# A change to a kernel

A Trainium2 kernel in raw Bass. Each change is traced through the code before it is run; then its result is given, and at the end why.

## The inputs

From the reference program:

~~~python
D_MODEL = 1024
BATCH = 1
SEQ = 1024
DEPTH = 1
EPS = 1e-6
CONV_DIM = 512
CONV_WIDTH = 31
NSA_HEADS = 8
NSA_KV_HEADS = 2
HEAD_DIM = 64
NSA_GROUP = NSA_HEADS // NSA_KV_HEADS
NSA_Q_DIM = NSA_HEADS * HEAD_DIM
NSA_KV_DIM = NSA_KV_HEADS * HEAD_DIM
CMP_LEN = 32
CMP_STRIDE = 16
CMP_HIDDEN = 128
SEL_BLOCK = 64
SEL_TOPK = 16
WINDOW = 512
Q_BLOCK = 128
FORCE_SCORE = 1e4
LRU_DIM = 512
LRU_HEADS = 8
LRU_BLOCK = LRU_DIM // LRU_HEADS
LRU_CONV_WIDTH = 4
LRU_C = 8.0
FFN_DIM = ((-(-8 * D_MODEL // 3)) + 255) // 256 * 256
IN_SIZES = [2 * CONV_DIM, NSA_Q_DIM, 6 * NSA_KV_DIM, 3 * NSA_HEADS, LRU_DIM, LRU_DIM]
IN_DIM = sum(IN_SIZES)
IN_SPLITS = [int(v) for v in np.cumsum(IN_SIZES)[:-1]]
N_BRANCH = 3
kernel_name = "hybrid_conv_nsa_rglru_adaln"
~~~

The reference program's inputs, by name, type and shape:

~~~text
x: float32 [1, 1024, 1024]
c: float32 [1, 1024]
w_mod: float32 [1, 1024, 6144]
b_mod: float32 [1, 6144]
norm_mix: float32 [1, 1024]
norm_ffn: float32 [1, 1024]
w_in: float32 [1, 1024, 3352]
conv_w_dw: float32 [1, 31, 512]
conv_b_dw: float32 [1, 512]
conv_ln_g: float32 [1, 512]
conv_ln_b: float32 [1, 512]
conv_w_out: float32 [1, 512, 1024]
nsa_pe_k: float32 [1, 32, 64]
nsa_w_ck1: float32 [1, 2048, 128]
nsa_w_ck2: float32 [1, 128, 64]
nsa_pe_v: float32 [1, 32, 64]
nsa_w_cv1: float32 [1, 2048, 128]
nsa_w_cv2: float32 [1, 128, 64]
nsa_w_out: float32 [1, 512, 1024]
lru_w_conv: float32 [1, 4, 512]
lru_b_conv: float32 [1, 512]
lru_w_a: float32 [1, 8, 64, 64]
lru_b_a: float32 [1, 512]
lru_w_x: float32 [1, 8, 64, 64]
lru_b_x: float32 [1, 512]
lru_lam: float32 [1, 512]
lru_w_out: float32 [1, 512, 1024]
w_merge: float32 [1, 1024, 3072]
b_merge: float32 [1, 3072]
w_out: float32 [1, 1024, 1024]
w_ffn_in: float32 [1, 1024, 5632]
w_ffn_out: float32 [1, 2816, 1024]
final_norm: float32 [1024]
~~~

## The kernel

This version passes the check below. Parts that the changes do not touch are left out, as marked.

~~~python
from contextlib import ExitStack
import numpy as np
import concourse.bass as bass
from concourse import mybir
F32 = mybir.dt.float32
F32R = mybir.dt.float32r
ALU = mybir.AluOpType
ACT = mybir.ActivationFunctionType
AX = mybir.AxisListType
P = 128
S = 1024
D = 1024
KT = D // P
TT = S // P
HW = 512
EPS = 1e-6
CONV = 512
CC = CONV // P
TAPS = 31
LTAPS = 4
HD = 64
HEADS = 8
CMP_LEN, CMP_STRIDE = 32, 16
NCMP = (S - CMP_LEN) // CMP_STRIDE + 1
WIN = 512
FFN = 2816
FP = FFN // (2 * P)
NEG = -1e30
SLOPES = [2.0 ** (-8.0 * (h + 1) / HEADS) for h in range(HEADS)]
ROWS = {}
# ... lines 31 to 36 left out
NROWS = _n
LX, LG, QQ, KS_, KW_ = 0, 4, 8, 12, 13
KC_, VC_, VS_, VW_, GA_ = 0, 1, 2, 3, 4
NUX = 14
FIRST = 11
LOOPED = 4
KB = 1024
def build(nc, t, out):
    ctx = ExitStack()
    with ctx:
        base = 16512
        def at(name, shape, dt, kb):
            return nc.alloc_sbuf_tensor_at(name, shape, dt, offset=base + int(kb * KB))
        def sem(name):
            return ctx.enter_context(nc.semaphore(name))
        PS = ctx.enter_context(nc.psum_tensor("PS", [P, 8, HW], F32))
        HH = at("HH", [P, KT, S], F32R, 0)
        HL = at("HL", [P, KT, S], F32R, 32)
        CV = at("CV", [P, CC + 1, S], F32, 64)
        UX = at("UX", [P, NUX, S], F32, 84)
        WR = at("WR", [P, KT, P], F32, 158)
        WH = at("WH", [P, 2, KT, P], F32R, 162)
        WL = at("WL", [P, 2, KT, P], F32R, 170)
        X = at("X", [P, TT, D], F32, 84)
        WM = at("WM", [P, 4, 2 * D], F32, 116)
        ACC0 = at("ACC0", [P, 2 * D], F32, 196)
        HT = at("HT", [P, 2, HW], F32, 190)
        STK = at("STK", [P, 3, P], F32, 194)
        JUNK = at("JUNK", [P, D], F32, 64)
        MP = at("MP", [P, 2, D], F32, 178)
        ACC = at("ACC", [P, D], F32, 186)
        W1 = at("W1", [P, CMP_LEN, P], F32, 64)
        ST = at("ST", [P, CMP_LEN, HD], F32, 104)
        HID = at("HID", [P, 2, HD], F32, 112)
        W2 = at("W2", [P, 2, HD], F32, 112.5)
        PEROW = at("PEROW", [P, 2, P], F32, 113)
        V = at("V", [P, TT, 2, P], F32, 140)
        GT = at("GT", [P, TT, 3 * HEADS], F32, 148)
        KC = at("KC", [P, HD], F32, 148.75)
        VC = at("VC", [P, P], F32, 149)
        BC = at("BC", [P, TT, NCMP], F32, 149.5)
        BS = at("BS", [P, S], F32, 151.5)
        BW = at("BW", [P, WIN + P], F32, 155.5)
        PB = at("PB", [P, 2, 1728], F32, 178)
        QS = at("QS", [P, S], F32, 191.5)
        OT = at("OT", [P, 2, P], F32, 195.5)
        PT = at("PT", [P, 2, 4, P], F32, 196.5)
        SG = at("SG", [P, 2, HW], F32, 112)
        GM = at("GM", [P, S], F32, 80)
        WB = at("WB", [P, 2, CC, P], F32, 148)
        YT = at("YT", [P, HW], F32, 156)
        MA = at("MA", [P, 4, S], F32, 132)
        MB = at("MB", [P, 4, S], F32, 178)
        XR = at("XR", [P, S], F32, 152)
        RA = at("RA", [P, S], F32, 194)
        RI = at("RI", [P, S], F32, 198)
        SQ = at("SQ", [P, CC, HW], F32, 194)
        RS = at("RS", [P, 2, HW], F32, 152)
        DG = at("DG", [P, KT, P], F32, 152)
        G1B = at("G1B", [P, D], F32, 196)
        G2B = at("G2B", [P, D], F32, 200)
        WOR = at("WOR", [P, 2, 4, HW], F32, 116)
        WOH = [at("WOH0", [P, KT, HW], F32R, 84), at("WOH1", [P, KT, HW], F32R, 132)]
        WOL = [at("WOL0", [P, KT, HW], F32R, 100), at("WOL1", [P, KT, HW], F32R, 180)]
        X1 = at("X1", [P, TT, D], F32, 148)
        XN = at("XN", [P, 4, D], F32, 64)
# ... lines 103 to 107 left out
        WFR = at("WFR", [P, 2, D], F32, 100)
        WFH = at("WFH", [P, 2, D], F32R, 108)
        WFL = at("WFL", [P, 2, D], F32R, 132)
        FH = at("FH", [P, 2, S], F32R, 140)
        FL = at("FL", [P, 2, S], F32R, 180)
        SA = at("SA", [P, 2, HW], F32, 188)
        FT = at("FT", [P, 2, HW], F32, 192)
        FNB = at("FNB", [P, D], F32, 64)
        CO = 204.0
        IDENT = at("IDENT", [P, P], F32, CO)
        ONES = at("ONES", [P, P], F32, CO + 0.5)
        COLS = at("COLS", [P, NROWS], F32, CO + 1.0)
        CW = at("CW", [P, CC, TAPS], F32, CO + 1.5)
        LCW = at("LCW", [P, CC, LTAPS], F32, CO + 2.0)
        MODC = at("MODC", [P, 48], F32, CO + 2.0625)
        SM = at("SM", [P, 128], F32, CO + 2.25)
        WAX = at("WAX", [P, 2, P], F32, CO + 2.78125)
        def sm(a, n):
            return SM[:, a:a + n]
        SSQ, RSTD, RTMP = sm(0, 8), sm(8, 8), sm(16, 8)
        GSC, GSH = sm(24, 8), sm(32, 8)
        SPT = [sm(40 + 4 * i, 4) for i in range(6)]
        SP8, NSP8 = sm(64, 4), sm(68, 4)
        ROWOK = sm(72, 1)
        CB = sm(73, 4)
        SLOPE, NSLOPE, QSC = sm(77, 2), sm(98, 2), sm(79, 1)
        NM = [sm(80, 3), sm(83, 3)]
        DEN = [sm(86, 3), sm(89, 3)]
        RR = [sm(92, 3), sm(95, 3)]
        GSC2, GSH2 = sm(100, 8), sm(108, 8)
        def col(name, i=0, n=1):
            a = ROWS[name][0] + i
            return COLS[:, a:a + n]
# ... lines 141 to 147 left out
            def __init__(s, n):
                s.square, s.recip, s.rstd = sem(n + "_square"), sem(n + "_recip"), sem(n + "_rstd")
                s.xhat, s.turned, s.plain = sem(n + "_xhat"), sem(n + "_turned"), sem(n + "_plain")
                s.hi, s.ready = sem(n + "_hi"), sem(n + "_ready")
        f1, f2, f3 = FormSems("h1"), FormSems("h2"), FormSems("final")
        class RingSems:
            def __init__(s, n):
                s.loaded = [sem(n + "_loaded0"), sem(n + "_loaded1")]
                s.hi, s.lo, s.mm, s.out = sem(n + "_hi"), sem(n + "_lo"), sem(n + "_mm"), sem(n + "_out")
        r1, r3 = RingSems("in"), RingSems("ffn")
        mp_loaded = [sem("mp_loaded0"), sem("mp_loaded1")]
        mp_used, mod_mm, modc_done = sem("mp_used"), sem("mod_mm"), sem("modc_done")
        vt_turned, v_ready = sem("vt_turned"), sem("v_ready")
        w1_loaded, w2_loaded = [sem("w1_loaded_k"), sem("w1_loaded_v")], sem("w2_loaded")
        pe_turned, st_ready, cmp_mm, hid_ready, cmp2_mm, kvc_ready = (
            sem("cmp_" + n) for n in ("pe_turned", "st", "mm", "hid", "mm2", "ready"))
        att_q, att_qsc, att_sc, att_mx, att_ex, att_tg, att_ev, att_pg, att_oo = (
            sem("att_" + n) for n in ("q", "qsc", "sc", "mx", "ex", "tg", "ev", "pg", "oo"))
        att_step, gated, glu_done, conv_steps = sem("att_step"), sem("gated"), sem("glu_done"), sem("conv_steps")
        lam_abs, lam_exp = sem("lam_abs"), sem("lam_exp")
        lru_x, lru_r, lru_rr, lru_i, lru_ab, lru_v, lru_sq, lru_gelu, y_lru_ready = (
            sem("lru_" + n) for n in ("x", "r", "rr", "i", "ab", "v", "sq", "gelu", "y"))
        ln_sum, ln_cent, ln_sq, ln_var, ln_rec, ln_rstd, ln_norm, y_conv_ready = (
# ... lines 171 to 182 left out
        def products(pe, bank, w, wl, slot, half, r, a=0, e=3 * KT):
            for n in range(a, e):
                wt, h = ((w, HH), (w, HL), (wl, HH))[n // KT]
                k = n % KT
                last = pe.matmul(PS[:, bank, :], wt[:, slot, k, :], h[:, k, half * HW:(half + 1) * HW],
                                 start=(n == 0), stop=(n == 3 * KT - 1))
            if e == 3 * KT:
                last.then_inc(r.mm, 1)
        def gate(eng, s, value):
            eng.wait_ge(s, value)
            eng.sem_inc(gated, 1)
        class Chain:
            def __init__(c, eng, s, base=0):
                c.eng, c.s, c.base, c.n = eng, s, base, 0
            def link(c, ins):
                c.n += 1
                ins.then_inc(c.s, 1)
                c.eng.wait_ge(c.s, c.base + c.n)
        STEPS = [(qi, g) for qi in reversed(range(TT)) for g in range(2)]
        NST = len(STEPS)
        def tiles(qi):
            lo = max(0, qi - WIN // P)
            return [(0, k, P * k) for k in range(qi + 1)] + \
                   [(1, k, S + P * (k - lo)) for k in range(lo, qi + 1)] + [(2, 0, S + WIN + P)]
        NGR = [-(-len(tiles(qi)) // 4) for qi, g in STEPS]
        GI, TI, OI = [], [], {}
# ... lines 209 to 219 left out
        BESIDE = [(1 + u // 2, 12 * (u % 2), 12 * (u % 2) + 12) for u in range(12)] + [(7, 6 * v, 6 * v + 6) for v in range(4)]
        ENDS = {u: h for u, (h, a, e) in enumerate(BESIDE) if e == 3 * KT}
        LINKS = 5 * NST + 2 + 2
        TAPS_AT = {u: n for u, n in zip(range(7, NST), (4, 4, 4, 4, 3, 3, 3, 3, 3))}
# ... lines 224 to 229 left out
        KV = 2 * CONV + HEADS * HD
        LCOL = KV + 6 * P + 3 * HEADS
        CHUNKS = [(KV, KC_), (KV + P, VC_), (KV + 3 * P, VS_), (KV + 5 * P, VW_), (KV + 6 * P, GA_), (KV + 2 * P, KS_),
                  (KV + 4 * P, KW_)] + [(None, QQ + j) for j in range(4)]
        LANDS = [16 * (i + 1) + 16 * max(0, i - 6) for i in range(FIRST)]
        EXTRA = 16 * 4
        block = ctx.enter_context(nc.Block())
        @block.sync
        def _(sp):
            for name, (a, n) in ROWS.items():
                src = t[name] if name == "c" else t[name][0:1, :]
                sp.dma_start(STK[a:a + n, 0, :], src.rearrange("a (r p) -> (a r) p", p=P)).then_inc(stack_loaded, 16)
            for c in range(CC):
                sp.dma_start(STK[TAPS * c:TAPS * (c + 1), 1, :], t["conv_w_dw"][0, :, c * P:(c + 1) * P]).then_inc(stack_loaded, 16)
# ... lines 244 to 250 left out
            def load_first(i):
                c0, u = CHUNKS[i]
                if i:
                    sp.wait_ge(r1.lo, i)
                if c0 is None:
                    for g in range(2):
                        a = 2 * CONV + g * 4 * HD + (u - QQ) * HD
                        sp.dma_start(WR[:, :, g * HD:(g + 1) * HD], w_in[:, :, a:a + HD]).then_inc(r1.loaded[0], 16)
                else:
                    sp.dma_start(WR[:], w_in[:, :, c0:c0 + P]).then_inc(r1.loaded[0], 16)
            def load_mod(m):
                for k in range(KT):
                    if m or k >= 2:
                        sp.wait_ge(mp_used, KT * m + k - 1)
                    sp.dma_start(MP[:, k % 2, :], w_mod[k, :, (m + 2) * D:(m + 3) * D]).then_inc(mp_loaded[k % 2], 16)
            def load_w1(a):
                for g in range(2):
                    sp.dma_start(W1[g * HD:(g + 1) * HD, :, :],
                                 t[f"nsa_w_c{'kv'[a]}1"][0].rearrange("(l d) n -> d l n", d=HD)).then_inc(w1_loaded[a], 16)
            for i in range(FIRST):
                load_first(i)
                if i % 2 and i < 8:
                    load_mod(i // 2)
                if i == 3:
                    sp.wait_ge(f1.square, TT)
                    load_w1(0)
                    sp.wait_ge(f1.turned, 16)
                    for a, kv in enumerate("kv"):
                        sp.dma_start(W2[:, a, :], t[f"nsa_w_c{kv}2"][0]).then_inc(w2_loaded, 16)
                        for g in range(2):
                            sp.dma_start(PEROW[0:CMP_LEN, a, g * HD:(g + 1) * HD], t[f"nsa_pe_{kv}"][0]).then_inc(w2_loaded, 16)
                if i == 8:
                    sp.wait_ge(cmp_mm, 1)
                    load_w1(1)
            with sp.Fori(0, 4) as j:
                for q, c0 in enumerate((0, CONV, LCOL, LCOL + CONV)):
                    sp.wait_ge(r1.lo, LOOPED * j + FIRST + q)
# ... lines 288 to 291 left out
            def load_gate_chunk(br, c, s_):
                gate(sp, r1.lo, 2 * c + (8 * br + s_ + 27))
                sp.dma_start(WR[:], wm[:, :, bass.ds(c * P + (s_ * 4 * P + (1, 2, 0)[br] * D), P)]).then_inc(r1.loaded[0], 16)
            def load_output_chunk(br, c, s_, first=False):
                if not first:
                    gate(sp, y_mm, 2 * c + (8 * br + s_ - 1))
                cols = bass.ds(c * P + s_ * 4 * P, P)
                if br == 0:
                    for g in range(2):
                        sp.dma_start(WB[g * HD:(g + 1) * HD, s_], wg[g, :, :, cols]).then_inc(wb_loaded[s_], 16)
                else:
                    sp.dma_start(WB[:, s_], wy[br][:, :, cols]).then_inc(wb_loaded[s_], 16)
            def load_merge(br, c):
                for s_ in range(2):
                    load_gate_chunk(br, c, s_)
                    load_output_chunk(br, c, s_)
            def load_wax(c, first=False):
                if first:
                    sp.wait_ge(const_zero, 2)
                else:
                    sp.wait_ge(lru_i, c)
                for a, w in enumerate((t["lru_w_a"], t["lru_w_x"])):
                    for i in range(2):
                        src = w[0, bass.ds(2 * c + i, 1)].rearrange("a i j -> (a i) j")
                        sp.dma_start(WAX[i * HD:(i + 1) * HD, a, i * HD:(i + 1) * HD], src).then_inc(wax_loaded, 16)
            load_wax(0, True)
            load_gate_chunk(0, 0, 0)
# ... lines 319 to 331 left out
            def load_wo(q):
                sp.dma_start(WOR[:, q % 2], wo[:, 4 * (q % 2):4 * (q % 2) + 4, (q // 2) * HW:(q // 2 + 1) * HW]).then_inc(wo_loaded[q % 2], 16)
# ... lines 334 to 347 left out
            def load_ffn(m, first):
                for q in range(4):
                    if not (first and q < 2):
                        gate(sp, r3.lo, 4 * m + q - 1)
                    sp.dma_start(WR3[:, q % 2], wfi[:, :, bass.ds((2 * m + q // 2) * P + (q % 2) * FFN, P)]).then_inc(r3.loaded[q % 2], 16)
                    if q == 1:
                        if first:
                            sp.wait_ge(wo_mm, TT)
                        else:
                            sp.wait_ge(wf_lo, m)
                        sp.dma_start(WFR[:], wfo[bass.ds(m, 1), :, :, :].rearrange("a p f n -> p (a f) n")).then_inc(wf_loaded, 16)
# ... lines 359 to 369 left out
        def _(pool):
            pool.memset(IDENT[:], 0.0).then_inc(const_zero, 1)
            pool.memset(WAX[:], 0.0).then_inc(const_zero, 1)
            pool.memset(ONES[:], 1.0).then_inc(const_set, 1)
# ... lines 374 to 377 left out
            for g in range(2):
                pool.wait_ge(const_set, 6 + g)
                pool.memset(QSC[g * HD:(g + 1) * HD, :], HD ** -0.5 / SLOPES[4 * g]).then_inc(const_set, 1)
            pool.wait_ge(const_set, 8)
            pool.wait_ge(const_zero, 2)
# ... lines 383 to 398 left out
            def lo(i, slot):
                pool.wait_ge(r1.hi, i + 1)
                pool.tensor_tensor(WL[:, slot], WR[:], WH[:, slot].bitcast(F32), ALU.subtract).then_inc(r1.lo, 1)
# ... lines 402 to 405 left out
            def lo3(i, slot):
                pool.wait_ge(r3.hi, i + 1)
                pool.tensor_tensor(WL3[:, slot], WR3[:, slot], WH3[:, slot].bitcast(F32), ALU.subtract).then_inc(r3.lo, 1)
            def scale(m):
                pool.wait_ge(wf_loaded, 16 * m + 16)
                pool.tensor_tensor(WFR[:], WFR[:], G2B[:].unsqueeze(1).to_broadcast([P, 2, D]), ALU.mult).then_inc(wf_scaled, 1)
# ... lines 412 to 432 left out
        def _(act):
            def stats(src, f, half, junk, waits):
                for i in range(4 * half, 4 * half + 4):
                    waits(i)
                    if i:
                        act.wait_ge(f.square, i)
                    act.activation(junk[:], src[:, i, :], ACT.Square, accum_out=SSQ[:, i:i + 1]).then_inc(f.square, 1)
                act.wait_ge(f.recip, half + 1)
                act.activation(RSTD[:, 4 * half:4 * half + 4], RTMP[:, 4 * half:4 * half + 4], ACT.Sqrt).then_inc(f.rstd, 1)
            def form(f, half, scale, shift, ht):
                for b in range(8 * half, 8 * half + 8):
                    k = b % KT
                    act.wait_ge(f.turned, b + 1)
                    if b >= 2:
                        act.wait_ge(f.ready, b - 1)
                    act.activation(ht[:, b % 2, :], PS[:, 4 + b % 4, :], ACT.Identity,
                                   bias=shift[:, k:k + 1], scale=scale[:, k:k + 1]).then_inc(f.plain, 1)
            for half in range(2):
                stats(X, f1, half, JUNK, lambda i: act.wait_ge(x_loaded[i // 2], 16))
# ... lines 452 to 454 left out
            def hi(i, slot, loaded):
                act.wait_ge(r1.loaded[0], loaded)
                act.activation(WH[:, slot], WR[:], ACT.Copy).then_inc(r1.hi, 1)
            def put(i, dst, bank, func=ACT.Copy):
                for half in range(2):
                    act.wait_ge(r1.mm, 2 * i + 1 + half)
                    act.activation(dst[:, half * HW:(half + 1) * HW], PS[:, bank + half, :], func).then_inc(r1.out, 1)
            hi(0, 0, LANDS[0])
            hi(1, 1, LANDS[1])
            ch = Chain(act, act_step)
            def hidden(a):
                act.wait_ge(cmp_mm, a + 1)
                ch.link(act.activation(CB[:, 2 * a:2 * a + 2], PS[:, 6:8, HD - 1], ACT.Copy))
                if a:
                    act.wait_ge(cmp2_mm, 1)
                for g in range(2):
                    act.activation(HID[:, g, 0:NCMP], PS[:, 6 + g, 0:NCMP], ACT.Gelu_apprx_tanh,
                                   bias=CB[:, 2 * a + g:2 * a + g + 1]).then_inc(hid_ready, 1)
            for i in range(FIRST):
                put(i, UX[:, CHUNKS[i][1], :], 2 * (i % 2))
                hi(i + 2, i % 2, LANDS[i + 2] if i + 2 < FIRST else 16 * (i + 3) + EXTRA)
                if i == 5:
                    for b in range(4):
                        act.wait_ge(vt_turned, b + 1)
                        act.activation(V[:, 4 * (b % 2):4 * (b % 2) + 4, b // 2, :], PS[:, 4 + b, :].rearrange("p (t f) -> p t f", t=4),
                                       ACT.Copy).then_inc(v_ready, 1)
                    act.wait_ge(vt_turned, 5)
                    logits = PS[:, 4, 0:TT * 3 * HEADS].rearrange("p (a b) -> p a b", b=3)
                    gates = GT[:].rearrange("p t (h b) -> p (t h) b", b=3)
                    act.activation(gates[:, :, 0:2], logits[:, :, 1:3], ACT.Sigmoid).then_inc(v_ready, 1)
                    act.activation(gates[:, :, 2:3], logits[:, :, 0:1], ACT.Sigmoid).then_inc(v_ready, 1)
                    hidden(0)
                if i == 6:
                    act.wait_ge(cmp2_mm, 1)
                    act.activation(KC[:, 0:NCMP], PS[:, 5, 0:NCMP], ACT.Copy).then_inc(kvc_ready, 1)
                if i == 9:
                    hidden(1)
            act.wait_ge(cmp2_mm, 2)
            act.activation(VC[0:NCMP, :], PS[0:NCMP, 5, 0:P], ACT.Copy).then_inc(kvc_ready, 1)
            act.wait_ge(r1.out, 2 * FIRST)
            act.wait_ge(const_set, 10)
            act.activation(QS[:], UX[:, QQ, :], ACT.Copy, scale=QSC).then_inc(att_q, 1)
            act.wait_ge(att_q, 1)
            with act.Fori(0, 4) as j:
                def exps(u):
                    qi, g = STEPS[u]
                    b, K, Kw = u % 2, P * (qi + 1), P * (min(qi, WIN // P) + 1)
                    act.wait_ge(att_mx, NST * j + u + 1)
                    for n, (a, e) in enumerate(((0, K), (S, S + Kw), (S + WIN + P, S + WIN + P + NCMP))):
                        act.activation(PB[:, b, a:e], PB[:, b, a:e], ACT.Exp, bias=NM[b][:, n:n + 1], scale=SLOPE[:, g:g + 1],
                                       accum_out=DEN[b][:, n:n + 1]).then_inc(att_ex, 1)
                def evac(u):
                    qi, g = STEPS[u]
                    n = len(tiles(qi))
                    for k in range(NGR[u]):
                        m = min(4, n - 4 * k)
                        if GI[u][k] >= 2:
                            act.wait_ge(att_pg, ng * j + GI[u][k] - 1)
                        act.wait_ge(att_tg, nt * j + TI[u][k] + 1)
                        act.activation(PT[:, GI[u][k] % 2, 0:m, :], PS[:, 4 + TI[u][k] % 2, 0:m * P].rearrange("p (a b) -> p a b", b=P),
                                       ACT.Copy).then_inc(att_ev, 1)
                def put_o(u):
                    qi = STEPS[u][0]
                    gate(act, att_tg, nt * j + OI[u] + 1)
                    act.activation(UX[:, bass.ds(j + QQ, 1), qi * P:(qi + 1) * P], PS[:, 4 + OI[u] % 2, 0:P], ACT.Copy).then_inc(att_ev, 1)
                def put_half(h):
                    q, half = h // 2, h % 2
                    if q == 1 and half == 0:
                        act.wait_ge(glu_done, 2 * j + 1)
                    if q == 3 and half == 0:
                        act.wait_ge(glu_done, 2 * j + 3)
                    cols = slice(half * HW, (half + 1) * HW)
                    dst = (CV[:, bass.ds(j + 1, 1), cols], SG[:, half, :], UX[:, bass.ds(j + LX, 1), cols], UX[:, bass.ds(j + LG, 1), cols])[q]
                    gate(act, r1.mm, 8 * j + (2 * FIRST + h + 1))
                    act.activation(dst, PS[:, 7, :], ACT.Sigmoid if q == 1 else ACT.Copy).then_inc(r1.out, 1)
                    if half:
                        hi(None, (FIRST + q) % 2, 64 * j + (16 * (FIRST + q + 3) + EXTRA))
# ... lines 532 to 542 left out
                put_o(NST - 1)
                act.activation(QSC, QSC, ACT.Copy, scale=SLOPES[0] / SLOPES[1]).then_inc(att_qsc, 1)
                act.wait_ge(att_sc, NST * j + NST)
                gate(act, att_qsc, j + 1)
                act.activation(QS[:], UX[:, bass.ds(j + QQ + 1, 1), :], ACT.Copy, scale=QSC).then_inc(att_q, 1)
                act.wait_ge(att_q, j + 2)
            def sig(br, c, s_, first=False):
                e = 2 * c + (8 * br + s_)
                name_at = (1, 2, 0)[br] * KT + 4 * s_ + ROWS["b_merge"][0]
                bias = COLS[:, bass.ds(c + name_at, 1)]
                for half in range(2):
                    if not first:
                        act.wait_ge(y_used, 2 * e + half - 1)
                    gate(act, r1.mm, 2 * e + (54 + half + 1))
                    act.activation(GM[:, half * HW:(half + 1) * HW], PS[:, 2 * ((27 + s_) % 2) + half, :], ACT.Sigmoid,
                                   bias=bias).then_inc(r1.out, 1)
                if not (br == 2 and isinstance(c, int) and c == 3):
                    hi(None, (27 + s_) % 2, 16 * e + (16 * 30 + EXTRA))
            act.wait_ge(lam_abs, 1)
            act.activation(SPT[2], SPT[1], ACT.Exp, scale=-1.0).then_inc(lam_exp, 1)
            def lru(c, first=False):
                sig(0, c, 0, first)
                gate(act, lru_r, c + 1)
                ba, bx = ROWS["lru_b_a"][0], ROWS["lru_b_x"][0]
                act.activation(RA[:], PS[:, 6:8, :], ACT.Sigmoid, bias=COLS[:, bass.ds(c + ba, 1)]).then_inc(lru_rr, 1)
                gate(act, lru_i, c + 1)
                act.activation(RI[:], PS[:, 6:8, :], ACT.Sigmoid, bias=COLS[:, bass.ds(c + bx, 1)]).then_inc(lru_ab, 1)
                x0 = UX[:, bass.ds(c + LX, 1), :]
                act.activation(x0, RA[:], ACT.Tanh, scale=SP8[:, bass.ds(c, 1)]).then_inc(lru_ab, 1)
                gate(act, lru_ab, 3 * c + 2)
                act.activation(RA[:], RA[:], ACT.Exp, scale=NSP8[:, bass.ds(c, 1)]).then_inc(lru_ab, 1)
                lg = UX[:, bass.ds(c + LG, 1), :]
                act.activation(lg, lg, ACT.Gelu_apprx_tanh).then_inc(lru_gelu, 1)
                gate(act, lru_v, c + 1)
                act.activation(x0, x0, ACT.Sqrt).then_inc(lru_sq, 1)
# ... lines 578 to 600 left out
            def wo_hi_part(q):
                act.wait_ge(wo_scaled, q + 1)
                act.activation(WOH[q // 2][:, 4 * (q % 2):4 * (q % 2) + 4, :], WOR[:, q % 2], ACT.Copy).then_inc(wo_hi, 1)
            sig(2, 0, 0)
            sig(2, 0, 1)
# ... lines 606 to 614 left out
            for k in range(KT):
                m = (MA, MB)[k // 4][:, k % 4, :]
                act.activation(HH[:, k, :], m, ACT.Copy).then_inc(m_hi, 1)
            act.wait_ge(m_ready, KT)
            wo_hi_part(2)
            wo_hi_part(3)
            def ffn_hi(slot, loaded, mm=None):
                act.wait_ge(r3.loaded[slot], loaded)
                if mm is not None:
                    act.wait_ge(r3.mm, mm)
                act.activation(WH3[:, slot], WR3[:, slot], ACT.Copy).then_inc(r3.hi, 1)
            for half in range(2):
                stats(X1, f2, half, JUNK2, lambda i: act.wait_ge(x1_done, TT + i + 1))
# ... lines 628 to 631 left out
            def ffn(m, first, last):
                for fi in range(2):
# ... lines 634 to 642 left out
                    if not first:
                        act.wait_ge(o_mm, 16 * m)
                    act.activation(FH[:, fi, :], FT[:].rearrange("p a b -> p (a b)"), ACT.Copy).then_inc(f_hi, 1)
                    if fi == 0:
                        act.wait_ge(wf_scaled, m + 1)
                        act.activation(WFH[:], WFR[:], ACT.Copy).then_inc(wf_hi, 1)
            ffn(0, True, False)
            with act.Fori(1, FP - 1) as m:
# ... lines 651 to 655 left out
        def _(pe):
# ... lines 657 to 659 left out
            pe.transpose(PS[:, 1, 0:CC * TAPS], STK[0:CC * TAPS, 1, :], IDENT[0:CC * TAPS, 0:CC * TAPS])
            pe.transpose(PS[:, 2, 0:CC * LTAPS], STK[0:CC * LTAPS, 2, :], IDENT[0:CC * LTAPS, 0:CC * LTAPS]).then_inc(stack_t, 1)
            def turn(src, f, half, at0, blocks=range(KT)):
                pe.wait_ge(f.xhat, 4 * half + 4)
                for b in (8 * half + k for k in blocks):
                    k = b % KT
                    if b >= 4:
                        pe.wait_ge(f.plain, b - 3)
                    for i in range(4):
                        last = pe.transpose(PS[:, 4 + b % 4, i * P:(i + 1) * P], src[:, at0 + i, k * P:(k + 1) * P], IDENT[:])
                    last.then_inc(f.turned, 1)
# ... lines 671 to 673 left out
            last.then_inc(mod0_mm, 1)
            turn(X, f1, 0, 0)
            turn(X, f1, 1, 4)
            pe.wait_ge(f1.ready, 16)
            pe.wait_ge(cols_ready, 1)
            def compress_in(a):
                pe.wait_ge(w2_loaded, 16 * 6)
                pe.wait_ge(v_ready, 4)
                if a:
                    pe.wait_ge(kvc_ready, 1)
                    pe.wait_ge(hid_ready, 2)
                pe.transpose(PS[:, 5, 0:CMP_LEN], PEROW[0:CMP_LEN, a, :], IDENT[0:CMP_LEN, 0:CMP_LEN]).then_inc(pe_turned, 1)
                pe.wait_ge(w1_loaded[a], 32)
                pe.wait_ge(st_ready, 3 * a + 3)
                for g in range(2):
                    rows = slice(g * HD, (g + 1) * HD)
                    for l in range(CMP_LEN):
                        last = pe.matmul(PS[:, 6 + g, 0:HD], W1[rows, l, :], ST[rows, l, :], start=(l == 0), stop=(l == CMP_LEN - 1))
                last.then_inc(cmp_mm, 1)
            def compress_out(a):
                pe.wait_ge(hid_ready, 2 * a + 2)
                for g in range(2):
                    if a == 0:
                        last = pe.matmul(PS[g * HD:(g + 1) * HD, 5, 0:NCMP], W2[:, 0, :], HID[:, g, 0:NCMP], start=True, stop=True)
                    else:
                        last = pe.matmul(PS[0:NCMP, 5, g * HD:(g + 1) * HD], HID[:, g, 0:NCMP], W2[:, 1, :], start=True, stop=True)
                last.then_inc(cmp2_mm, 1)
            for i in range(FIRST):
# ... lines 702 to 714 left out
                if i == 5:
# ... lines 716 to 721 left out
                        last.then_inc(vt_turned, 1)
                    n = 3 * HEADS
                    pe.wait_ge(v_ready, 1)
                    for tok in range(TT):
                        last = pe.transpose(PS[:, 4, tok * n:(tok + 1) * n], UX[0:n, GA_, tok * P:(tok + 1) * P], IDENT[0:n, 0:n])
                    last.then_inc(vt_turned, 1)
                    compress_in(0)
                if i == 6:
                    compress_out(0)
                if i == 9:
                    compress_in(1)
            compress_out(1)
            pe.wait_ge(kvc_ready, 2)
            pe.wait_ge(r1.out, 2 * FIRST)
            pe.wait_ge(modc_done, 4)
            pe.wait_ge(table_made, 7)
            with pe.Fori(0, 4) as j:
                def scores(u):
# ... lines 740 to 748 left out
                    for b, (a, e) in enumerate(((K - Kw, K - Kw + min(Kw, HW)), (K - Kw + HW, K))):
                        if e > a:
                            pe.matmul(PS[:, 2 + b, 0:e - a], q, UX[rows, KW_, a:e], start=True, stop=True)
                    pe.matmul(PS[:, 3, P:P + NCMP], q, KC[rows, 0:NCMP], start=True, stop=True).then_inc(att_sc, 1)
                def beside(h, a, e):
                    q, half = h // 2, h % 2
                    if a == 0:
                        pe.wait_ge(r1.out, 8 * j + (2 * FIRST + h))
                        pe.wait_ge(r1.lo, LOOPED * j + (FIRST + q + 1))
                    products(pe, 7, WH, WL, (FIRST + q) % 2, half, r1, a, e)
                def turn_p(u, k):
                    qi, g = STEPS[u]
                    if TI[u][k] >= 2:
                        gate(pe, att_ev, nt * j + TI[u][k] - 1)
                    for i, (br, kt, a) in enumerate(tiles(qi)[4 * k:4 * k + 4]):
                        m = NCMP if br == 2 else P
                        last = pe.transpose(PS[0:m, 4 + TI[u][k] % 2, i * P:(i + 1) * P], PB[:, u % 2, a:a + m], IDENT[:])
                    last.then_inc(att_tg, 1)
                def turn_o(u):
                    pe.wait_ge(att_ev, nt * j + OI[u] - 1)
                    pe.wait_ge(att_oo, NST * j + u + 1)
                    pe.transpose(PS[:, 4 + OI[u] % 2, 0:P], OT[:, STEPS[u][0] % 2, :], IDENT[:]).then_inc(att_tg, 1)
                def pv(u, k):
                    qi, g = STEPS[u]
# ... lines 773 to 807 left out
            Y = [[UX[:, QQ + k, :] for k in range(CC)], [UX[:, LG + k, :] for k in range(CC)], [CV[:, k, :] for k in range(CC)]]
# ... lines 809 to 825 left out
            def lru_products(a, c):
                for half in range(2):
                    last = pe.matmul(PS[:, 6 + half, :], WAX[:, a, :], XR[:, half * HW:(half + 1) * HW], start=True, stop=True)
                last.then_inc((lru_r, lru_i)[a], 1)
            def lru(c, first=False):
                def r_part():
                    pe.wait_ge(wax_loaded, 64 * c + 64)
                    pe.wait_ge(lru_x, c + 1)
                    if not first:
                        pe.wait_ge(lru_ab, 3 * c)
                    lru_products(0, c)
                merge(0, c, 0, r_part, first)
                pe.wait_ge(lru_rr, c + 1)
                lru_products(1, c)
                merge(0, c, 1)
# ... lines 841 to 843 left out
            def ln_sums():
                pe.wait_ge(lru_ab, 12)
                for half in range(2):
                    for c in range(CC):
                        last = pe.matmul(PS[:, 6 + half, :], ONES[:], CV[:, c, half * HW:(half + 1) * HW], start=(c == 0), stop=(c == CC - 1))
                    last.then_inc(ln_sum, 1)
            def ln_vars(half):
                pe.wait_ge(ln_sq, half + 1)
                for c in range(CC):
                    last = pe.matmul(PS[:, 6 + half, :], ONES[:], SQ[:, c, :], start=(c == 0), stop=(c == CC - 1))
                last.then_inc(ln_var, 1)
# ... lines 855 to 912 left out
            def ffn(m, first):
                for q in range(4):
                    pe.wait_ge(r3.lo, 4 * m + q + 1)
                    if not (first and q < 2):
                        pe.wait_ge(f_prod, 4 * m + 2 * (q // 2))
                    for half in range(2):
                        products(pe, 2 * (q % 2) + half, WH3, WL3, q % 2, half, r3)
                    if q == 1 and not first:
                        out_mm(m - 1)
                        pe.wait_ge(o_added, 16 * m)
# ... lines 923 to 927 left out
        def _(dve):
# ... lines 929 to 936 left out
            def mod0(k):
                dve.wait_ge(wm_loaded[k % 4], 16 * (k // 4 + 1))
                if k == 0:
                    ins = dve.tensor_scalar(ACC0[:], WM[:, 0, :], ccol[:, 0:1], None, ALU.mult)
                else:
                    dve.wait_ge(wm_used, k)
                    ins = dve.scalar_tensor_tensor(ACC0[:], WM[:, k % 4, :], ccol[:, k:k + 1], ACC0[:], ALU.mult, ALU.add)
                ins.then_inc(wm_used, 1)
            def rstd(f, half):
                a = slice(4 * half, 4 * half + 4)
                dve.wait_ge(f.square, 4 * half + 4)
                link(dve.tensor_scalar(RTMP[:, a], SSQ[:, a], 1.0 / D, EPS, ALU.mult, ALU.add))
                dve.reciprocal(RTMP[:, a], RTMP[:, a]).then_inc(f.recip, 1)
                dve.wait_ge(f.rstd, half + 1)
            def split(f, half0, ht):
                for b in range(8 * half0, 8 * half0 + 8):
                    half, k = b // KT, b % KT
                    cols = slice(half * HW, (half + 1) * HW)
                    dve.wait_ge(f.plain, b + 1)
                    dve.tensor_copy(HH[:, k, cols], ht[:, b % 2, :]).then_inc(f.hi, 1)
                    dve.wait_ge(f.hi, b + 1)
                    dve.tensor_tensor(HL[:, k, cols], ht[:, b % 2, :], HH[:, k, cols].bitcast(F32), ALU.subtract).then_inc(f.ready, 1)
# ... lines 959 to 974 left out
            def mod(m):
                for k in range(KT):
                    dve.wait_ge(mp_loaded[k % 2], 64 * m + 16 * (k // 2 + 1))
                    if k == 0:
                        if m:
                            dve.wait_ge(mod_mm, m)
                        ins = dve.tensor_scalar(ACC[:], MP[:, 0, :], ccol[:, 0:1], None, ALU.mult)
                    else:
                        dve.wait_ge(mp_used, KT * m + k)
                        ins = dve.scalar_tensor_tensor(ACC[:], MP[:, k % 2, :], ccol[:, k:k + 1], ACC[:], ALU.mult, ALU.add)
                    ins.then_inc(mp_used, 1)
            def modc(m):
                dve.wait_ge(mod_mm, m + 1)
                dve.tensor_tensor(MODC[:, 8 * m + 16:8 * m + 24], PS[:, 4, 0:8], col("b_mod", 8 * m + 16, 8), ALU.add).then_inc(modc_done, 1)
            def stage(a):
                src = UX[:, KC_ + a, :].rearrange("p (c l) -> p l c", l=CMP_STRIDE)
                dve.wait_ge(r1.out, 2 * a + 2)
                if a:
                    dve.wait_ge(cmp_mm, 1)
                dve.tensor_copy(ST[:, 0:CMP_STRIDE, 0:NCMP], src[:, :, 0:NCMP]).then_inc(st_ready, 1)
                dve.tensor_copy(ST[:, CMP_STRIDE:CMP_LEN, 0:NCMP], src[:, :, 1:NCMP + 1]).then_inc(st_ready, 1)
                dve.wait_ge(pe_turned, a + 1)
                dve.tensor_copy(ST[:, :, NCMP], PS[:, 5, 0:CMP_LEN]).then_inc(st_ready, 1)
            for m in range(3):
                mod(m)
                modc(m)
            stage(0)
            mod(3)
            modc(3)
# ... lines 1004 to 1009 left out
            with dve.Fori(0, 4) as j:
# ... lines 1011 to 1025 left out
                def outputs(u):
# ... lines 1027 to 1038 left out
                    ch.link(dve.scalar_tensor_tensor(o, PS[:, 6, HD:2 * HD], r[:, 1:2], o, ALU.mult, ALU.add))
                    dve.scalar_tensor_tensor(o, PS[:, 6, 2 * HD:3 * HD], r[:, 2:3], o, ALU.mult, ALU.add).then_inc(att_oo, 1)
                def glu():
                    for half in range(2):
                        v = CV[:, bass.ds(j + 1, 1), half * HW:(half + 1) * HW]
                        dve.wait_ge(r1.out, 8 * j + (2 * FIRST + 3 + half))
                        dve.tensor_tensor(v, v, SG[:, half, :].unsqueeze(1), ALU.mult).then_inc(glu_done, 1)
                    dve.wait_ge(glu_done, 2 * j + 3)
                def taps(a, e):
                    cb = ROWS["conv_b_dw"][0]
                    for shift in range(a, e):
                        w = CW[:, bass.ds(j, 1), TAPS - 1 - shift].rearrange("p a -> p a")
                        res, src = CV[:, bass.ds(j, 1), shift:S], CV[:, bass.ds(j + 1, 1), 0:S - shift]
                        if shift == 0:
                            ins = dve.tensor_scalar(res, src, w, COLS[:, bass.ds(j + cb, 1)], ALU.mult, ALU.add)
                        else:
                            dve.wait_ge(conv_steps, TAPS * j + shift)
                            ins = dve.scalar_tensor_tensor(res, src, w, res, ALU.mult, ALU.add)
                        ins.then_inc(conv_steps, 1)
                maxima(0)
                done = 0
# ... lines 1060 to 1086 left out
            def add_branch(br, c, s_):
                e = 2 * c + (8 * br + s_)
                for half in range(2):
# ... lines 1090 to 1094 left out
                    if br == 0:
                        dve.tensor_tensor(dst, GM[:, cols].unsqueeze(1), ps, ALU.mult).then_inc(y_used, 1)
                    else:
                        dve.tensor_tensor(YT[:].unsqueeze(1), GM[:, cols].unsqueeze(1), ps, ALU.mult).then_inc(y_used, 1)
# ... lines 1099 to 1102 left out
            N_LRU = 8
# ... lines 1104 to 1108 left out
                def w(n):
                    return LCW[:, bass.ds(c, 1), n].rearrange("p a -> p a")
# ... lines 1111 to 1134 left out
            def over_c(ap):
                return ap.unsqueeze(1).to_broadcast([P, CC, HW])
# ... lines 1137 to 1164 left out
            def scale_wo(q):
                dve.wait_ge(wo_loaded[q % 2], 16 * (q // 2) + 16)
                g = G1B[:, (q // 2) * HW:(q // 2 + 1) * HW].unsqueeze(1).to_broadcast([P, 4, HW])
                dve.tensor_tensor(WOR[:, q % 2], WOR[:, q % 2], g, ALU.mult).then_inc(wo_scaled, 1)
            def lo_wo(q):
                dve.wait_ge(wo_hi, q + 1)
                ks = slice(4 * (q % 2), 4 * (q % 2) + 4)
                dve.tensor_tensor(WOL[q // 2][:, ks, :], WOR[:, q % 2], WOH[q // 2][:, ks, :].bitcast(F32), ALU.subtract).then_inc(wo_lo, 1)
# ... lines 1173 to 1189 left out
            def add_out(i):
                tok, cols = i % TT, slice((i // TT) * HW, (i // TT + 1) * HW)
                dve.wait_ge(wo_mm, i + 1)
                dve.wait_ge(x1_loaded[tok // 2], 16)
                dve.tensor_tensor(X1[:, tok, cols], X1[:, tok, cols], PS[:, i % 4, :], ALU.add).then_inc(x1_done, 1)
            def xhat(half):
                rstd(f2, half)
                for i in range(4):
                    if half and i == 0:
                        dve.wait_ge(f2.turned, 8)
                    dve.tensor_scalar(XN[:, i, :], X1[:, 4 * half + i, :], RSTD[:, 4 * half + i:4 * half + i + 1], None,
                                      ALU.mult).then_inc(f2.xhat, 1)
# ... lines 1202 to 1208 left out
            def product(m, fi, first):
                for half in range(2):
                    dve.wait_ge(f_gate, 4 * m + 2 * fi + half + 1)
                    dve.wait_ge(r3.mm, 8 * m + 4 * fi + 3 + half)
                    if not (first and fi == 0):
                        dve.wait_ge(f_lo, 2 * m + fi)
                    dve.tensor_tensor(FT[:, half, :], SA[:, half, :], PS[:, 2 + half, :], ALU.mult).then_inc(f_prod, 1)
            def add_ffn(m):
                for i in range(16):
                    tok, cols = i // 2, slice((i % 2) * HW, (i % 2 + 1) * HW)
                    dve.wait_ge(o_mm, 16 * m + i + 1)
                    dve.tensor_tensor(X1[:, tok, cols], X1[:, tok, cols], PS[:, 4 + i % 4, :], ALU.add).then_inc(o_added, 1)
# ... lines 1221 to 1233 left out
_INS = ["x", "c", "w_mod", "b_mod", "norm_mix", "norm_ffn", "w_in", "conv_w_dw", "conv_b_dw", "conv_ln_g",
# ... lines 1235 to 1237 left out
def kernel(**inputs):
# ... lines 1239 to 1242 left out
    for name in _INS:
        a = np.ascontiguousarray(inputs[name])
        arrays[f"in_{name}"] = a
        aps[name] = nc.dram_tensor(f"in_{name}", a.shape, mybir.dt.from_np(a.dtype), kind="ExternalInput").ap()
    out = nc.dram_tensor("out_0", (1, S, D), F32, kind="ExternalOutput").ap()
# ... lines 1248 to 1251 left out
~~~

## The check

Each version is built for the chip and then run in the instruction-level simulator with its race detector on. The run must end, and the outputs must be finite and agree with the reference within bounds. A version can fail by a data race, a semaphore race, a deadlock, NaN or inf, wrong values, a read of memory that it has not written, or a refusal by the build. The simulator fills memory that was never written with NaN and refuses most reads of bytes that still belong to an earlier tile. The race detector takes semaphore waits and drains, with what follows from them, as order. Queue order serves between TensorE's matmuls and transposes, except in the row-tile case below; on another engine it does not order a compute instruction's write after an earlier compute instruction's read, whatever the distance. It also counts as data races, when nothing orders them, two engines on one PSUM bank and 32-partition quadrant, reads included; two matmuls from different row tiles of one tiling mode into one bank and quadrant; and two Pool instructions in which different Q7 cores both read or both write the same 16 partitions, the cores being counted from each operand's start partition. A wait on an engine's compute instruction covers its earlier compute instructions. Most reads of SBUF or PSUM bytes last written under another tensor's name are refused, padding included.

## Change 1, to the kernel above

~~~diff
--- before.py
+++ after.py
@@ -65,9 +65,11 @@
         JUNK = at("JUNK", [P, D], F32, 64)
         MP = at("MP", [P, 2, D], F32, 178)
         ACC = at("ACC", [P, D], F32, 186)
-        W1 = at("W1", [P, CMP_LEN, P], F32, 64)
-        ST = at("ST", [P, CMP_LEN, HD], F32, 104)
-        HID = at("HID", [P, 2, HD], F32, 112)
+        W1 = at("W1", [P, CMP_LEN // 2, P], F32, 64)
+        ST = at("ST", [P, CMP_LEN // 2, NCMP], F32, 104)
+        ST2 = at("ST2", [P, 2, CMP_LEN // 2, NCMP], F32, 72)
+        PET = at("PET", [P, 2, CMP_LEN // 2], F32, 114)
+        HID = at("HID", [P, 2, NCMP], F32, 112)
         W2 = at("W2", [P, 2, HD], F32, 112.5)
         PEROW = at("PEROW", [P, 2, P], F32, 113)
         V = at("V", [P, TT, 2, P], F32, 140)
@@ -161,6 +163,7 @@
         w1_loaded, w2_loaded = [sem("w1_loaded_k"), sem("w1_loaded_v")], sem("w2_loaded")
         pe_turned, st_ready, cmp_mm, hid_ready, cmp2_mm, kvc_ready = (
             sem("cmp_" + n) for n in ("pe_turned", "st", "mm", "hid", "mm2", "ready"))
+        st_crossed = sem("cmp_st_crossed")
         att_q, att_qsc, att_sc, att_mx, att_ex, att_tg, att_ev, att_pg, att_oo = (
             sem("att_" + n) for n in ("q", "qsc", "sc", "mx", "ex", "tg", "ev", "pg", "oo"))
         att_step, gated, glu_done, conv_steps = sem("att_step"), sem("gated"), sem("glu_done"), sem("conv_steps")
@@ -264,9 +267,7 @@
                         sp.wait_ge(mp_used, KT * m + k - 1)
                     sp.dma_start(MP[:, k % 2, :], w_mod[k, :, (m + 2) * D:(m + 3) * D]).then_inc(mp_loaded[k % 2], 16)
             def load_w1(a):
-                for g in range(2):
-                    sp.dma_start(W1[g * HD:(g + 1) * HD, :, :],
-                                 t[f"nsa_w_c{'kv'[a]}1"][0].rearrange("(l d) n -> d l n", d=HD)).then_inc(w1_loaded[a], 16)
+                sp.dma_start(W1[:], t[f"nsa_w_c{'kv'[a]}1"][0].rearrange("(l p) n -> p l n", p=P)).then_inc(w1_loaded[a], 16)
             for i in range(FIRST):
                 load_first(i)
                 if i % 2 and i < 8:
@@ -277,8 +278,7 @@
                     sp.wait_ge(f1.turned, 16)
                     for a, kv in enumerate("kv"):
                         sp.dma_start(W2[:, a, :], t[f"nsa_w_c{kv}2"][0]).then_inc(w2_loaded, 16)
-                        for g in range(2):
-                            sp.dma_start(PEROW[0:CMP_LEN, a, g * HD:(g + 1) * HD], t[f"nsa_pe_{kv}"][0]).then_inc(w2_loaded, 16)
+                        sp.dma_start(PEROW[0:CMP_LEN // 2, a, :], t[f"nsa_pe_{kv}"][0].rearrange("(l o) d -> l (o d)", o=2)).then_inc(w2_loaded, 16)
                 if i == 8:
                     sp.wait_ge(cmp_mm, 1)
                     load_w1(1)
@@ -464,12 +464,18 @@
             ch = Chain(act, act_step)
             def hidden(a):
                 act.wait_ge(cmp_mm, a + 1)
-                ch.link(act.activation(CB[:, 2 * a:2 * a + 2], PS[:, 6:8, HD - 1], ACT.Copy))
+                ch.link(act.activation(CB[:, a:a + 1], PS[:, 7, 0:1], ACT.Copy))
                 if a:
                     act.wait_ge(cmp2_mm, 1)
+                act.activation(HID[:], PS[:, 6, 0:2 * NCMP].rearrange("p (g n) -> p g n", g=2), ACT.Gelu_apprx_tanh,
+                               bias=CB[:, a:a + 1]).then_inc(hid_ready, 1)
+            def cross(a):
+                act.wait_ge(st_ready, 5 * a + 4)
+                if a:
+                    act.wait_ge(cmp_mm, 1)
                 for g in range(2):
-                    act.activation(HID[:, g, 0:NCMP], PS[:, 6 + g, 0:NCMP], ACT.Gelu_apprx_tanh,
-                                   bias=CB[:, 2 * a + g:2 * a + g + 1]).then_inc(hid_ready, 1)
+                    o = 1 - g
+                    act.dma_start(ST2[o * HD:(o + 1) * HD, g, :, :], ST[g * HD:(g + 1) * HD, :, :]).then_inc(st_crossed, 16)
             for i in range(FIRST):
                 put(i, UX[:, CHUNKS[i][1], :], 2 * (i % 2))
                 hi(i + 2, i % 2, LANDS[i + 2] if i + 2 < FIRST else 16 * (i + 3) + EXTRA)
@@ -483,10 +489,13 @@
                     gates = GT[:].rearrange("p t (h b) -> p (t h) b", b=3)
                     act.activation(gates[:, :, 0:2], logits[:, :, 1:3], ACT.Sigmoid).then_inc(v_ready, 1)
                     act.activation(gates[:, :, 2:3], logits[:, :, 0:1], ACT.Sigmoid).then_inc(v_ready, 1)
+                    cross(0)
+                if i == 6:
                     hidden(0)
-                if i == 6:
+                if i == 7:
                     act.wait_ge(cmp2_mm, 1)
                     act.activation(KC[:, 0:NCMP], PS[:, 5, 0:NCMP], ACT.Copy).then_inc(kvc_ready, 1)
+                    cross(1)
                 if i == 9:
                     hidden(1)
             act.wait_ge(cmp2_mm, 2)
@@ -677,21 +686,23 @@
             pe.wait_ge(f1.ready, 16)
             pe.wait_ge(cols_ready, 1)
             def compress_in(a):
-                pe.wait_ge(w2_loaded, 16 * 6)
+                nl = CMP_LEN // 2
+                pe.wait_ge(w2_loaded, 16 * 4)
                 pe.wait_ge(v_ready, 4)
                 if a:
                     pe.wait_ge(kvc_ready, 1)
-                    pe.wait_ge(hid_ready, 2)
-                pe.transpose(PS[:, 5, 0:CMP_LEN], PEROW[0:CMP_LEN, a, :], IDENT[0:CMP_LEN, 0:CMP_LEN]).then_inc(pe_turned, 1)
-                pe.wait_ge(w1_loaded[a], 32)
-                pe.wait_ge(st_ready, 3 * a + 3)
-                for g in range(2):
-                    rows = slice(g * HD, (g + 1) * HD)
-                    for l in range(CMP_LEN):
-                        last = pe.matmul(PS[:, 6 + g, 0:HD], W1[rows, l, :], ST[rows, l, :], start=(l == 0), stop=(l == CMP_LEN - 1))
+                    pe.wait_ge(hid_ready, 1)
+                pe.transpose(PS[:, 5, 0:nl], PEROW[0:nl, a, :], IDENT[0:nl, 0:nl]).then_inc(pe_turned, 1)
+                pe.wait_ge(w1_loaded[a], 16)
+                pe.wait_ge(st_ready, 5 * a + 5)
+                pe.wait_ge(st_crossed, 32 * a + 32)
+                for l in range(nl):
+                    pe.matmul(PS[:, 6, 0:2 * NCMP], W1[:, l, :], ST2[:, :, l, :], start=(l == 0), stop=(l == nl - 1))
+                for l in range(nl):
+                    last = pe.matmul(PS[:, 7, 0:1], W1[:, l, :], PET[:, a, l:l + 1], start=(l == 0), stop=(l == nl - 1))
                 last.then_inc(cmp_mm, 1)
             def compress_out(a):
-                pe.wait_ge(hid_ready, 2 * a + 2)
+                pe.wait_ge(hid_ready, a + 1)
                 for g in range(2):
                     if a == 0:
                         last = pe.matmul(PS[g * HD:(g + 1) * HD, 5, 0:NCMP], W2[:, 0, :], HID[:, g, 0:NCMP], start=True, stop=True)
@@ -725,8 +736,9 @@
                     for tok in range(TT):
                         last = pe.transpose(PS[:, 4, tok * n:(tok + 1) * n], UX[0:n, GA_, tok * P:(tok + 1) * P], IDENT[0:n, 0:n])
                     last.then_inc(vt_turned, 1)
+                if i == 6:
                     compress_in(0)
-                if i == 6:
+                if i == 7:
                     compress_out(0)
                 if i == 9:
                     compress_in(1)
@@ -987,14 +999,21 @@
                 dve.wait_ge(mod_mm, m + 1)
                 dve.tensor_tensor(MODC[:, 8 * m + 16:8 * m + 24], PS[:, 4, 0:8], col("b_mod", 8 * m + 16, 8), ALU.add).then_inc(modc_done, 1)
             def stage(a):
-                src = UX[:, KC_ + a, :].rearrange("p (c l) -> p l c", l=CMP_STRIDE)
+                nl = CMP_LEN // 2
                 dve.wait_ge(r1.out, 2 * a + 2)
                 if a:
+                    dve.wait_ge(st_crossed, 32)
                     dve.wait_ge(cmp_mm, 1)
-                dve.tensor_copy(ST[:, 0:CMP_STRIDE, 0:NCMP], src[:, :, 0:NCMP]).then_inc(st_ready, 1)
-                dve.tensor_copy(ST[:, CMP_STRIDE:CMP_LEN, 0:NCMP], src[:, :, 1:NCMP + 1]).then_inc(st_ready, 1)
+                for g in range(2):
+                    rows = slice(g * HD, (g + 1) * HD)
+                    src = UX[rows, KC_ + a, :].rearrange("p (c l o) -> p o l c", o=2, l=nl // 2)
+                    for o, dst in ((g, ST2[rows, g]), (1 - g, ST[rows])):
+                        for h in range(2):
+                            ls = slice(h * nl // 2, (h + 1) * nl // 2)
+                            ins = dve.tensor_copy(dst[:, ls, :], src[:, o, :, h:h + NCMP])
+                        ins.then_inc(st_ready, 1)
                 dve.wait_ge(pe_turned, a + 1)
-                dve.tensor_copy(ST[:, :, NCMP], PS[:, 5, 0:CMP_LEN]).then_inc(st_ready, 1)
+                dve.tensor_copy(PET[:, a, :], PS[:, 5, 0:nl]).then_inc(st_ready, 1)
             for m in range(3):
                 mod(m)
                 modc(m)
~~~

### Trace

1. The hunks in order.
- Buffers: W1 halves to [P,16,P] at 64; ST becomes [P,16,63] at 104; new ST2 [P,2,16,63] at 72; new PET [P,2,16] at 114; HID becomes [P,2,63].
- New semaphore st_crossed.
- `load_w1`: one DMA instead of two. PEROW: one DMA per a.
- ACT: `hidden` becomes one bias copy from bank 7 and one Gelu from bank 6. New `cross` issues two DMAs ST→ST2. `hidden(0)` moves to i=6; the KC copy and `cross(1)` go to i=7.
- PE: `compress_in` is 16+16 matmuls with new wait values; `compress_in(0)` moves to i=6, `compress_out(0)` to i=7.
- DVE: `stage` makes eight copies and one PET copy, with five st_ready increments.

2. Space, in bytes per partition. W1 is 16·128·4 = 8192, so 64–72 KB. ST2 is 2·16·63·4 = 8064 and ends below 80. ST is 4032, 104–108. HID is 504, below W2 at 112.5. PEROW is 1024, 113–114, and PET is 128, from 114. No two live names here overlap. ST, HID, PEROW and PET lie in old X (84–116) and in UX[5] and UX[7], which are LG chunks written only in the later loop.

3. Do the layouts agree? W1 row 128l+p goes to partition p = 64o+d, so position 2l+o of the window. `stage` views a token as 16c + 2l + o, with h taking c from h to h+62; slice h·8..h·8+8 holds window position 16h+2l+o. Head g sits on partitions 64g. For o=g the copy goes straight to `ST2[rows, g]`. For o=1-g it goes to ST on the same rows, and `ST2[o * HD:(o + 1) * HD, g]` receives it by DMA. Every one of the 128×2×16×63 words of ST2 is written. PEROW packs (o d) in the same order, and its transpose gives PET[p,l]. The bias is W1ᵀ·PET in bank 7, column 0. Values match.

4. Legality. Moving operand `ST2[:, :, l, :]` is 2×63 = 126 columns, matching PS[:,6,0:126], one bank. DVE copies stay on their partitions. DMA moves between partition halves in SBUF only. `hidden` reads PSUM as a 3-D view of one contiguous 126-column run. All operand starts are 4-byte multiples.

5. Semaphore totals. w2_loaded: 2·(1+1)·16 = 64, and the wait is 64. w1_loaded[a]: 16, waited 16. st_ready: 5 per stage; ACT waits 4 and 9, PE waits 5 and 10. st_crossed: 32 per stage; PE waits 32 and 64. hid_ready: one per a; waits 1 and 2. Could the second pair of DMAs fill the first count? `cross(1)` waits for st_ready 9, whose increments follow `dve.wait_ge(st_crossed, 32)`. The pairs never overlap, and only the full sum is waited for, as the Trainium skill's DMA page requires.

6. Reuse of the staging buffers. ST is rewritten in stage(1) after st_crossed 32, so both DMA reads have ended. ST2 is rewritten by DVE after cmp_mm 1, and by the ACT DMA after cmp_mm 1 too. W1 is reloaded after `sp.wait_ge(cmp_mm, 1)`. HID is rewritten after cmp2_mm 1. Does the first write of ST2 or ST hit a live reader? JUNK is 64–68, outside ST2; stage(0) waits r1.out 2, which follows f1.ready and every transpose of X.

7. PSUM. Banks 5–7: compress_in(0) waits v_ready 4, past all four V copies. DVE's read of bank 5 precedes st_ready 5, then cmp_mm, hid_ready and compress_out(0). compress_in(1) waits kvc_ready 1 for bank 5 and hid_ready 1, which covers the earlier bias copy in bank 7. Clean.

8. Deadlock on the first trips. SP at i=5 loads mod(2), which DVE consumes before stage(0). ACT at i=5 waits st_ready 4, which DVE gives before it needs pe_turned. PE at i=6 needs r1.lo 7, from hi(6) at ACT i=4. Then its transpose gives pe_turned 1, DVE leaves stage(0) and runs mod(3), SP can finish load_mod(3) and load_first(8), so ACT's hi(8) at i=6 is served. hidden(0) follows cmp_mm 1, and PE's compress_out(0) at i=7 follows. No ring among the printed lines.

9. ACT at i=7 in `cross(1)` waits st_ready 9. PE at i=8 can proceed meanwhile: hi(8) and put(6) came earlier. Even the products of i=9 need only hi(9) and put(7), both before `cross(1)`. DVE's stage(1) call is in a left-out part; no printed wait blocks it.

10. Removed order: compress_out(0) at i=6 used to wait for hid_ready, which covered ACT's reads of the logits in bank 4. Now compress_in(0) waits only v_ready 4, while the logit reads give 5 and 6. st_crossed proves the DMA landed, not that ACT's earlier reads finished. Who writes bank 4 next? modc(3) reads PS[:,4,0:8], and mod(3) follows stage(0), so that PE matmul comes after compress_in(0)'s transpose. PE from i=8 would have put(6) behind it, assuming the usual bank-reuse wait. The line and its waits are left out. At i=7 it would need its own wait on v_ready 6, and ahead of compress_in(0) at i=6 it would close a ring through mp_used. Neither can be asserted.

11. Into the loop: CV and LG bytes (but for CV[:, 0], which DVE's taps write after a wait on ACT's later r1.out) are overwritten by ACT after hidden(1) waited for cmp_mm 2, which covers ST2, ST via st_crossed 64, W1 and PET reads by PE. HID is last read before cmp2_mm 2, which ACT waits for.

12. Weighing: the riskiest new access is the DMA into ST2's crossed rows, closed by `pe.wait_ge(st_crossed, 32 * a + 32)`. The one open point is the unseen fourth mod matmul on bank 4; a race would come first there, and a hang next. Printed lines show no fault, so the forecast is a pass with reserve.

Verdict before the run: it passes the check (chance of passing: 62 in 100).

### Result

The version passed the check.

## Why change 1 passed

A near version failed with a data race:

~~~text
RaceCondition: Single-core race (core 0)
READ(ST_65) without proper synchronization with prior op WRITE(ST_65) which is DVE instruction #112, but this READ is only synchronized with DVE instructions through #111. The current op is SDMA packets on HWDGE queue of Activation (qActDynamicHW) engines 0,1,2,3,4,5,6,7,8,9,10,11,12,13,14,15 (#3 on engine 0).
Prior Instruction I-6014 : DVE TensorCopy out=[dt.float32@ST_65_set+64512:[[1008, 64], [1, 504]]] in=[dt.float32@UX_52_set+918528:[[14336, 64], [2, 8], [16, 63]]] 
[cut]
~~~

From that version to this one:

~~~diff
--- before.py
+++ after.py
@@ -471,5 +471,5 @@
                                bias=CB[:, a:a + 1]).then_inc(hid_ready, 1)
             def cross(a):
-                act.wait_ge(st_ready, 4 * a + 4)
+                act.wait_ge(st_ready, 5 * a + 4)
                 if a:
                     act.wait_ge(cmp_mm, 1)
~~~

The easiest place to break is the second `cross`, whose ACT-queue DMA reads `ST[g * HD:(g + 1) * HD, :, :]` straight after DVE fills it. Each `stage` increments `st_ready` five times: four after pairs of staging copies, and one after the `PET` copy. When `stage(0)` ends the count is 5, so the four copy pairs of `stage(1)` bring it to 6, 7, 8 and 9. `act.wait_ge(st_ready, 5 * a + 4)` waits for 4 and then for 9, exactly the last pair.

The near version's `4 * a + 4` gives the same 4 at a=0 but 8 at a=1. That leaves out the pair g=1, o=0, which writes `ST[rows]` from partition 64. The message names that write: the out offset 64512 is 64·1008, and the in offset 918528 is 64·14336+1024, the `VC_` row with o=0, h=0. It is DVE #112, while the reading Activation-queue DMA is ordered only through #111. The other printed wait, on `cmp_mm`, belongs to the first pass and does not cover this write.

The deciding rule is that a wait must count every increment up to the producer, those for other consumers included. It comes from the code's count and the message. The near version on a chip: not run.

The trace in hindsight. Step 5 decided it: "st_ready: 5 per stage; ACT waits 4 and 9" is the count that the near version gets wrong, and it recounts correctly. Step 12 chose the landing in `ST2` as the riskiest access, while the near version broke on the DMA's source, `ST`. Step 10 rested on left-out lines: the place and waits of the fourth mod matmul on bank 4. The pass settles that doubt for the simulator only: no race or hang came up there.

To carry over. When a semaphore gains increments per pass and one waiter needs only some of them, recount its value on the second pass: a wrong stride can give the right value at a=0 and come up short at a=1.
